# A change to a kernel

A Trainium2 kernel in raw Bass. Each change is traced through the code before it is run; then its result is given, and at the end why.

## The inputs

From the reference program:

~~~python
D_MODEL = 1024
BATCH = 1
SEQ = 256
DEPTH = 1
CHUNK = 64
CONV_DIM = D_MODEL
CONV_WIDTH = 31
GLA_HEADS = 4
GLA_DK = D_MODEL // 2
GLA_DV = D_MODEL
GLA_HK = GLA_DK // GLA_HEADS
GLA_HV = GLA_DV // GLA_HEADS
GATE_RANK = 16
GATE_TAU = 16.0
N_GROUPS = 8
EXPERTS_PER_GROUP = 8
N_EXPERTS = N_GROUPS * EXPERTS_PER_GROUP
TOP_K = 2
D_EXPERT = D_MODEL // 2
MOE_BLOCK = 128
LN_EPS = 1e-5
RMS_EPS = 1e-6
DEEPNORM_ALPHA = (2.0 * DEPTH) ** 0.25
DEEPNORM_BETA = (8.0 * DEPTH) ** -0.25
IN_SPLITS = (CONV_DIM, CONV_DIM, GLA_DK, GLA_DK, GLA_DV, GLA_DV, GATE_RANK, D_MODEL, D_MODEL)
D_IN_PROJ = sum(IN_SPLITS)
N_BRANCH = 4
BRANCH_W = D_MODEL // N_BRANCH
NEG_BIG = -1e30
LOG_FLOOR = 1e-30
HG_HEADS = 4
HG_DK = 128
HG_DV = BRANCH_W // HG_HEADS
POOL_WINDOWS = (2, 4, 8, 16)
POOL_GROUP = BRANCH_W // len(POOL_WINDOWS)
SA_HEADS = 4
SA_DH = BRANCH_W // SA_HEADS
IDX_HEADS = 8
IDX_DH = 64
TOPK_MAX = 256
Q_BLOCK = 128
N_MEM = 256
MEM_HEADS = 4
N_IN = sum(SPLIT_SIZES)
def setup_inputs(seed=0):
    out = dict(first_inputs(seed))
    for name, value in second_inputs(seed + 1).items():
        if name != "x":
            out[name + "_2"] = value
    return out
def setup_inputs(seed=0):
    import zlib
    import numpy as np
    out = dict(_drawn_inputs(seed))
    spreads = {}
    factors = {'b_in': 2.784,
     'conv_b': 3.034,
     'conv_ln_b': 4.501,
     'b_conv_out': 3.788,
     'b_gate_up': 2.757,
     'gla_norm_g': 2.8,
     'b_router_group': 5.668,
     'b_router_expert': 5.751,
     'norm_mem_2': 4.41}
    for name, (base, spread) in spreads.items():
        noise = np.random.default_rng([zlib.crc32(name.encode()), seed]).standard_normal(out[name].shape)
        drawn = base * np.exp(spread * noise) if base else spread * noise
        out[name] = __import__('jax').numpy.asarray(drawn.astype(out[name].dtype))
    for name, factor in factors.items():
        out[name] = (out[name] * factor).astype(out[name].dtype)
    return out
~~~

## The kernel

This version passes the check below. Parts that the changes do not touch are left out, as marked.

~~~python
from contextlib import ExitStack
import numpy as np
import concourse.bass as bass
from concourse import mybir
F32 = mybir.dt.float32
F32R = mybir.dt.float32r
I32 = mybir.dt.int32
ALU = mybir.AluOpType
ACT = mybir.ActivationFunctionType
AX = mybir.AxisListType.X
P = 128
T = 256
TT = T // P
D = 1024
DT = D // P
CHUNK = 64
NC = T // CHUNK
# ... lines 18 to 20 left out
GDK, GDV, RANK = 512, 1024, 16
NG, EPG, NE = 8, 8, 64
# ... lines 23 to 28 left out
HH, HDV = 4, 64
# ... lines 30 to 32 left out
FT = FF // P
# ... lines 34 to 38 left out
SHARED_COLS = 8 * 2048 + (RING - RING2) * SLOT_COLS
# ... lines 40 to 52 left out
CONST_SIZES = dict(ident=P, after=P, before=P, ones=P, j1024=P, j256=P, j64=P, chunk_of=2,
# ... lines 54 to 57 left out
    at, out = 0, {}
# ... lines 59 to 66 left out
CON, NCON = columns(CONST_SIZES)
# ... lines 68 to 72 left out
    put = lambda n, v: c.__setitem__((slice(None), slice(CON[n][0], sum(CON[n]))), v)
# ... lines 74 to 100 left out
    def __init__(self, sem, name):
        self.full = [sem(f"{name}_full{b}") for b in range(8)]
        self.free = [sem(f"{name}_free{b}") for b in range(8)]
        self.uses, self.place, self.turn = [0] * 8, {}, 0
    def take(self, pe, group):
        b = self.turn % 8
        self.turn += 1
        if self.uses[b]:
            pe.wait_ge(self.free[b], self.uses[b])
        self.uses[b] += 1
        self.place[group] = (b, self.uses[b])
        return b
    def wait_full(self, eng, group):
        b, n = self.place[group]
        eng.wait_ge(self.full[b], n)
        return b
    def wait_read(self, eng, group):
        b, n = self.place[group]
        eng.wait_ge(self.free[b], n)
# ... lines 120 to 122 left out
    def __init__(self, sem, name, slabs, places):
        self.slabs, self.places, self.last_group = slabs, dict(zip(slabs, places)), {}
        self.landed = {s: sem(f"{name}_landed{s}") for s in sorted(set(places))}
        self.count, self.before, last = {}, {}, {}
        for s, place in zip(slabs, places):
            self.before[s] = last.get(place)
            before = self.count[last[place]] if place in last else 0
            self.count[s] = before + 16 * (2 if s.startswith("br") else 0 if s == "a0" else 1)
            last[place] = s
    def wait_landed(self, pe, slab):
        pe.wait_ge(self.landed[self.slot(slab)], self.count[slab])
        return self.slot(slab)
    def slot(self, slab):
        return self.places[slab]
    def load(self, sp, banks, slab, dst, src):
        self.wait_free(sp, banks, slab)
        sp.dma_start(dst, src).then_inc(self.landed[self.slot(slab)], 16)
# ... lines 140 to 143 left out
    def __init__(self, eng):
        self.eng, self.count = eng, {}
    def done(self, ins, sem):
        ins.then_inc(sem, 1)
        self.count[sem.name] = self.count.get(sem.name, 0) + 1
        self.eng.wait_ge(sem, self.count[sem.name])
# ... lines 150 to 157 left out
IN_SLABS = ["g0", "a1", "g1", "k", "v0", "v1", "q", "r0", "r1", "ga0", "ga1", "gb0", "gb1"]
# ... lines 159 to 164 left out
class Chip:
    def __init__(self, nc, ctx, d):
        self.nc, self.ctx, self.d = nc, ctx, d
        self.names, self.lines = {}, {}
        sb = lambda name, cols, dt=F32: ctx.enter_context(nc.sbuf_tensor(name, [P, cols], dt))
        with nc.sbuf_tensor("shared", [P, SHARED_COLS], F32) as self.shared:
            pass
        self.parts_of = sb("parts", SHARED_COLS, F32R)
# ... lines 173 to 179 stand in the diff
        self.small = sb("small", GH * NC + GH)
        with nc.sbuf_tensor("rowbuf", [P, DT * T], F32) as self.rowbuf:
            pass
        self.rowbuf_parts = sb("rowbuf_parts", DT * T, F32R)
        self.stats = sb("stats", NSTAT)
        self.rounds_int = sb("rounds_int", 1, I32)
        self.psum = ctx.enter_context(nc.psum_tensor("psum", [P, 8, 512], F32))
        self.banks1 = self.banks2 = Banks(self.sem, "bank")
        self.ring1 = Ring(self.sem, "ring1", SLABS1, [(RING1_FIRST + i) % RING2 for i in range(len(SLABS1))])
        self.ring2 = Ring(self.sem, "ring2", SLABS2, PLACES2)
        self.ring2.before["ff1"] = "o0"
    def sem(self, name):
        if name not in self.names:
            self.names[name] = self.ctx.enter_context(self.nc.semaphore(name))
        return self.names[name]
    def line(self, name, eng):
        return self.lines.setdefault(name, Line(eng))
    def A(self, slot, cols=2048, at=0):
        if slot >= 4:
            a = (slot - 4) * 2048 + at
# ... lines 200 to 205 stand in the diff
        if at >= RING2 * SLOT_COLS:
            a = at - RING2 * SLOT_COLS + 8 * 2048
            return self.shared[:, a:a + cols]
        return self.ring[:, at:at + cols]
    def tiles(self, slot, n, w=T, at=0):
        return self.A(slot, n * w, at).rearrange("p (k t) -> p k t", k=n)
    def c(self, name):
        a, n = CON[name]
        return self.con[:, a:a + n]
# ... lines 215 to 217 left out
    def v(self, name, i=0, n=1):
        a = VEC[name][0] + i
        return self.vec[:, a:a + n]
    def row(self, name, at=0, n=None):
# ... lines 222 to 227 left out
        place = dict(b_out=(self.arena, 2 * 2048 + D), ln1_g=(self.arena, 3 * 2048), ln1_b=(self.arena, 3 * 2048 + D),
                     ln2_g=(self.rowbuf, 0), ln2_b=(self.rowbuf, D), n_mix_post=(self.arena, 3 * 2048),
                     n_ffn_pre=(self.arena, 3 * 2048 + D), n_ffn_post=(self.rowbuf, 0))
        buf, at = place[name]
# ... lines 232 to 238 left out
    def f_low(self, rows=RANK):
# ... lines 240 to 248 left out
    def slab(self, slot, k=DT):
        return self.ring_cols(slot * SLOT_COLS, SLOT_COLS).rearrange("p (k n) -> p k n", k=k)
def pe_group(K, pe, banks, group, weights, acts, out=(slice(0, P), slice(0, T)), bias=None):
    b = banks.take(pe, group)
    o = K.psum[out[0], b, out[1]]
    n = len(weights)
    for k in range(n):
        m = pe.matmul(o, weights[k], acts[k], start=(k == 0), stop=(k == n - 1 and bias is None))
    if bias is not None:
        m = pe.matmul(o, K.con[32:33, CON["ones"][0]:CON["ones"][0] + P], bias, start=False, stop=True)
    m.then_inc(banks.full[b], 1)
def ps_cols(K, b, n):
    return K.psum[:, b, 0:n]
def keep_clocked(K, pe, banks, group, n):
    b = banks.take(pe, group)
    for _ in range(n):
        m = pe.matmul(K.psum[:, b, 0:T], K.c("ident"), K.con[:, CON["after"][0]:CON["after"][0] + T], start=True, stop=True)
    m.then_inc(banks.full[b], 1)
    pe.drain().then_inc(banks.free[b], 1)
def pe_slab_tiles(K, pe, banks, ring, slab, groups, acts, first=0, last=True):
    w = K.slab(ring.wait_landed(pe, slab))
    for m, group in enumerate(groups):
        c = (first + m) * P
        pe_group(K, pe, banks, group, [w[:, k, c:c + P] for k in range(DT)], [acts[:, k, :] for k in range(DT)])
    if last:
        ring.last_group[slab] = groups[-1]
# ... lines 275 to 280 left out
def turn_rows(K, pe, banks, name, rows, t, halves=(0, 1)):
    for half in halves:
# ... lines 283 to 301 left out
        ins = line.eng.tensor_tensor(x[:, m, :], x[:, m, :], K.psum[:, b, 0:T], ALU.subtract)
# ... lines 303 to 307 left out
def three_passes(pe, out, w, x, start, stop):
    pe.matmul(out, w[0], x[0], start=start, stop=False)
    pe.matmul(out, w[0], x[1], start=False, stop=False)
    return pe.matmul(out, w[1], x[0], start=False, stop=stop)
def act_std(K, line, banks, group, out, eps):
    b = banks.wait_full(line.eng, group)
    line.read(line.eng.activation(out, K.psum[:, b, 0:T], ACT.Sqrt, bias=K.c(eps)), banks, group)
def dve_rstd(K, line, banks, group, out):
    banks.wait_read(line.eng, group)
    line.done(line.eng.reciprocal(out, out), K.sem("dve_steps"))
def wide(ap, n):
    p, w = ap.shape
    return ap.unsqueeze(1).to_broadcast([p, n, w])
def upad(K):
    return K.arena[:, 2048:2048 + DT * (T + PAD)].rearrange("p (k t) -> p k t", k=DT)
class InSplit:
    SLABS = ["g0", "a1", "g1", "k", "v0", "v1", "q", "r0", "r1", "ga0", "ga1"]
    ROWS = ("k", "v0", "v1")
    BUFS = 3
    def __init__(self, K):
        self.K = K
        self.x = [K.parts(s).rearrange("p (k t) -> p k t", k=DT) for s in (11, 15)]
        self.units = 4 * len(self.SLABS)
    def unit(self, slab):
        return 4 * self.SLABS.index(slab)
    def part(self, n, low):
        k = 2 if self.SLABS[n // 4] in self.ROWS else DT
        return self.K.parts(12 + n % self.BUFS, 1024, 1024 * low).rearrange("p (k n) -> p k n", k=k)
    def source(self, eng, n):
        slab, i = self.SLABS[n // 4], n % 4
        w = self.K.slab(self.K.ring1.wait_landed(eng, slab))
        return w[:, 2 * i:2 * i + 2, :] if slab in self.ROWS else w[:, :, i * P:(i + 1) * P]
    def wait_read(self, eng, n):
        slab, i = self.SLABS[n // 4], n % 4
        if slab not in self.ROWS:
            name = slab[:-1] if slab[-1] in "01" else slab
            self.K.banks1.wait_full(eng, f"{name}{i + (4 if slab[-1] == '1' else 0)}")
        elif i == 3:
            self.K.banks1.wait_full(eng, f"{slab}_{TT - 1}")
        else:
            eng.wait_ge(self.K.sem("rows_read"), 3 * self.ROWS.index(slab) + i + 1)
    def high(self, L, n):
        src = self.source(L.eng, n)
        if n >= self.BUFS:
            self.wait_read(L.eng, n - self.BUFS)
        L.done(L.eng.activation(self.part(n, 0), src, ACT.Copy), self.K.sem("in_high"))
    def low(self, L, n):
        src = self.source(L.eng, n)
        L.eng.wait_ge(self.K.sem("in_high"), n + 1)
        L.done(L.eng.tensor_tensor(self.part(n, 1), src, self.part(n, 0).bitcast(F32), ALU.subtract),
# ... lines 358 to 363 stand in the diff
    tiles = lambda name, a, n: [f"{name}{m}" for m in range(a, a + n)]
    q = K.tiles(5, GH)
# ... lines 366 to 381 left out
    def slab_tiles(slab, name, a, some=range(4)):
# ... lines 383 to 391 left out
    for slab, name, a in (("g0", "g", 0), ("a1", "a", 4), ("g1", "g", 4)):
# ... lines 393 to 466 left out
    for pair in range(2):
# ... lines 468 to 473 left out
        m.then_inc(B.full[b], 1)
    slab_tiles("ga1", "ga", 4)
    pe.drain().then_inc(S("moe_read0"), FREED)
# ... lines 477 to 483 left out
    pe_group(K, pe, B, "conv_mean", [K.c("j1024")] * DT, [conv[:, j, :] for j in range(DT)])
    pe_slab_tiles(K, pe, B, R, "go1", tiles("go", 4, 2), y, last=False)
# ... lines 486 to 518 stand in the diff
    def logits(t, half):
        group = f"logits{t}"
        b = B.place[group][0] if half else B.take(pe, group)
        B.wait_read(pe, f"turn_x{t}_{half}")
        for k in range(4 * half, 4 * half + 4):
            m = pe.matmul(ps_cols(K, b, NG + NE), V.x[:, k, t * P:(t + 1) * P], V.w_router[:, k, :], start=(k == 0),
# ... lines 525 to 544 stand in the diff
    sg = K.tiles(4, DT)
    def evac(group, out, func, bias=0.0, scale=1.0, rows=slice(0, P), cols=slice(0, T)):
        b = B.wait_full(act, group)
        L.read(act.activation(out, ps[rows, b, cols], func, bias=bias, scale=scale), B, group)
# ... lines 549 to 556 left out
    def softplus():
# ... lines 558 to 560 left out
        flat = K.A(10, TT * GDK)
        L.done(act.activation(flat, K.A(10, TT * GDK, TT * GDK), ACT.Abs), S("soft_steps"))
        L.done(act.activation(flat, flat, ACT.Exp, scale=-1.0), S("soft_steps"))
        L.done(act.activation(flat, flat, ACT.Ln, bias=1.0), S("soft"))
    def outputs(slab, i):
        if slab in ("g0", "g1"):
# ... lines 567 to 582 left out
        elif slab in ("v0", "v1"):
# ... lines 584 to 589 left out
        elif slab in ("r0", "r1"):
            m = i + 4 * int(slab[1])
            evac(f"r{m}", K.tiles(7, DT)[:, m, :], ACT.Silu, bias=K.v("b_r", m))
        elif slab in ("ga0", "ga1"):
# ... lines 594 to 600 left out
    for n in range(split.units + split.BUFS):
        if n < split.units:
            split.high(L, n)
        done = n - split.BUFS
        if done < 0:
            continue
        slab, i = InSplit.SLABS[done // 4], done % 4
# ... lines 608 to 610 left out
        elif slab in ("r0", "r1") and i % 2:
# ... lines 612 to 615 left out
        elif slab == "ga0" and i == 1:
            b = B.wait_full(act, "o_ms")
            L.read(act.activation(K.stat("o_rstd", 0, TT * GH), ps[:, b, 0:TT * GH], ACT.Sqrt, bias=K.c("rms_eps")),
# ... lines 619 to 626 stand in the diff
    act_std(K, L, B, "conv_var", K.rstd(0), "ln_eps")
    act.preload_act_table(ACT.Silu)
    act.wait_ge(S("conv_normed"), 1)
# ... lines 630 to 636 stand in the diff
        L.done(act.activation(K.stat("sd", t), K.stat("mean_var", 2 * t + 1), ACT.Sqrt, bias=K.c("ln_eps")), S("row_sd"))
    def turned_rows(t, half):
        g = f"turn_x{t}_{half}"
# ... lines 640 to 650 stand in the diff
    ps = K.psum
    u = upad(K)
    L.done(dve.memset(K.f_low(RANK + 1), 1.0), S("ones_row"))
# ... lines 654 to 656 left out
    for m in range(DT):
        dve.wait_ge(S("x_high"), m + 1)
# ... lines 659 to 662 left out
    taps, tap, after, turn = S("taps"), [0] * DT, [0] * DT, [0]
# ... lines 664 to 729 left out
        done = n - split.BUFS
# ... lines 731 to 742 left out
        elif n in (30, 32, 34, 36):
            next_state((n - 30) // 2)
        elif n in (39, 40):
# ... lines 746 to 759 left out
    ga, gb, m8 = K.tiles(8, DT), K.tiles(9, DT), K.tiles(2, DT)
    def gate_gla(m):
        b = B.wait_full(dve, f"go{m}")
        B.wait_read(dve, f"gb{m}")
        L.read(dve.tensor_tensor(gb[:, m, :], ps[:, b, 0:T], gb[:, m, :], ALU.mult), B, f"go{m}")
    def gate_conv(m):
        b = B.wait_full(dve, f"co{m}")
        B.wait_read(dve, f"ga{m}")
# ... lines 768 to 775 stand in the diff
    for m in (4, 5):
# ... lines 777 to 804 stand in the diff
            for t in range(TT):
                L.done(dve.scalar_tensor_tensor(x1[:, t, :], x1[:, t, :], ALPHA1, K.gain("b_out"), ALU.mult, ALU.add),
# ... lines 807 to 812 stand in the diff
        b = B.wait_full(dve, g)
        L.read(dve.tensor_tensor(x1[:, t, cols], ps[:, b, :], x1[:, t, cols], ALU.add), B, g)
        L.done(dve.bn_stats(K.stat("bn", 12 * t + 6 * s, 6), x1[:, t, cols]), S("dve_steps"))
    def gathered(t):
        L.done(dve.bn_aggr(K.stat("mean_var", 2 * t, 2), K.stat("bn", 12 * t, 12)), S("ln1_stats"))
# ... lines 818 to 820 left out
        L.done(dve.tensor_scalar(K.stat("part", t), K.stat("mean_var", 2 * t), K.stat("rstd", t), -1.0, ALU.mult, ALU.mult),
               S("dve_steps"))
        L.done(dve.scalar_tensor_tensor(W.logits[:, t, :], W.router_const[:, 0:NG + NE], K.stat("part", t),
                                        W.router_const[:, NG + NE:], ALU.mult, ALU.add), S("dve_steps"))
    def centred(t):
        B.wait_full(dve, f"turn_x{t}_1")
        L.done(dve.scalar_tensor_tensor(x1[:, t, :], x1[:, t, :], K.stat("mean_var", 2 * t), K.gain("ln1_g"),
                                        ALU.subtract, ALU.mult), S("dve_steps"))
    def logits(t):
# ... lines 830 to 847 stand in the diff
def scaled_rows(K, L, t):
    x1 = K.tiles(1, TT, D)
    L.done(L.eng.scalar_tensor_tensor(x1[:, t, :], x1[:, t, :], K.stat("rstd", t), K.gain("ln1_b"), ALU.mult, ALU.add),
           K.sem("x1"))
def block1_sp(K, sp):
    S, R, d = K.sem, K.ring1, K.d
# ... lines 854 to 858 left out
        cols = slice(1024 * half, 1024 * half + 1024)
# ... lines 860 to 866 left out
    def load(slab):
        if slab in IN_SLABS:
            src = d["w_in"][IN_SLABS.index(slab)]
        else:
            w = dict(co="w_conv_out", go="w_gla_out", wo="w_out")[slab[:2]]
            src = d[w][int(slab[2])]
        before = R.before[slab]
        if before in InSplit.SLABS:
# ... lines 875 to 881 left out
    for slab in SLABS1[2:-4]:
        load(slab)
    sp.wait_ge(S("o_squares"), 1)
    sp.dma_start(moe_views(K).w_router, d["w_router"].rearrange("(k p) n -> p k n", p=P)).then_inc(S("router_in"), 16)
    sp.dma_start(K.A(5, NG + NE, 1610)[32:33, :], d["rows"][:, ROW["b_rt"][0]:NROW]).then_inc(S("router_in"), 16)
    sp.wait_ge(S("gla_conv"), GLA_CONV["gla_in"])
    K.banks1.wait_full(sp, "ga7")
    sp.dma_start(K.tiles(10, DT), d["mem"].rearrange("(k p) t -> p k t", p=P)).then_inc(S("second_in"), 16)
# ... lines 890 to 897 stand in the diff
    sp.dma_start(K.tiles(1, TT, D), d["x_rows"].rearrange("(t p) n -> p t n", p=P)).then_inc(S("x_rows_in"), 16)
    load("wo1")
    sp.wait_ge(S("conv_act"), DT)
    for name in ("ln1_g", "ln1_b"):
        K.load_gain(sp, name)
def load_params(K, eng):
    S, d = K.sem, K.d
    eng.dma_start(K.vec[:, :], d["vecs"]).then_inc(S("params_in"), 16)
    eng.dma_start(K.con[:, :], d["consts"]).then_inc(S("params_in"), 16)
    eng.dma_start(K.rowbuf[32:33, 0:NROW], d["rows"]).then_inc(S("params_in"), 16)
    eng.dma_start(K.w_gate_up(), d["w_gate_up"]).then_inc(S("params_in"), 16)
CUTS = 2
SLAB_COLS = 2 * SLOT_COLS
SLABS3 = [(name, cut) for name in ("w1", "w3", "w2") for cut in range(CUTS)]
RSLABS = 4
PAIR = 2
# ... lines 914 to 920 stand in the diff
        x_rows = K.tiles(1, TT, D)
        total = K.tiles(2, TT, D)
# ... lines 923 to 929 left out
        w_router = K.tiles(5, DT, NG + NE)
        place = K.tiles(5, TT, NE, 576)
        weight = K.tiles(5, TT, NE, 704)
        chosen = K.tiles(5, TT, NE, 832)
    return V
class MoeRing:
    EXTRA = {1: 0}
    def __init__(self, K):
        self.K = K
    def turn(self, i, first=False):
        return i - (sum(e < i for e in self.EXTRA) if first else len(self.EXTRA))
    def slab(self, t, k):
        place = PLACES[t % RSLABS]
        if place >= RING:
            cols = self.K.A(6 + 2 * (place - RING), SLAB_COLS)
        else:
            cols = self.K.ring_cols(place * SLOT_COLS, SLAB_COLS)
        return cols.rearrange("p (e k n) -> p e k n", e=QUAD, k=k)
    def quarters(self):
        K = self.K
# ... lines 950 to 960 left out
    def wait_landed(self, eng, n, t):
        eng.wait_ge(self.landed(t), n * (16 * USES) + 16 * (t // RSLABS + 1))
    def wait_passed(self, eng, n, i):
        t = self.turn(i)
        eng.wait_ge(self.passed(t), n * USES + t // RSLABS + FREED + 1)
# ... lines 966 to 972 stand in the diff
             out=(slice(0, P), slice(0, NE)))
    pe_group(K, pe, B, "chose", [K.c("ones"), K.c("ones")], [V.chosen[:, 0, :], V.chosen[:, 1, :]],
# ... lines 975 to 978 left out
    def quad(pair, half, first=False):
        n = pair * PAIR + half
        pe.wait_ge(S("sel_built"), n * 4 + 2)
        if first and half == 0:
            pe.wait_ge(S("x1"), TT)
        else:
            pe.wait_ge(S("total_added"), n * 4)
        def pick(a, b):
# ... lines 987 to 996 left out
        for name, bank in zip(("w1", "w3"), MOE_BANK["up"]):
# ... lines 998 to 1021 left out
        bank = MOE_BANK["turn_sel"]
# ... lines 1023 to 1063 left out
    for half in range(PAIR):
# ... lines 1065 to 1068 left out
        for half in range(PAIR):
            quad(pair, half)
    pe.drain().then_inc(S("moe_over"), 1)
def moe_act(K, act):
    S, ps, B, L = K.sem, K.psum, K.banks1, K.line("act", act)
    V = moe_views(K)
    W = router_views(K)
    act.wait_ge(S("group_below"), 1)
    for t in range(TT):
        L.done(act.activation(W.gexp[:, t, :], W.logits[:, t, 0:NG], ACT.Exp, bias=W.group_max[:, t:t + 1],
                              accum_out=W.gsum[:, t:t + 1]), S("group_exp"))
# ... lines 1080 to 1085 stand in the diff
    L.done(act.activation(W.over, W.over, ACT.Copy, accum_out=W.count), S("rounds_counted"))
    ring, bound = MoeRing(K), act.alloc_register("act_rounds")
    last_of = lambda half, name: ring.index(half, name, CUTS - 1)
    def quad(pair, half):
        n = pair * PAIR + half
        act.wait_ge(S("picked"), n * 2 + 2)
        act.activation(K.A(3, 512, 512), ps[:, MOE_BANK["pick"][1], :], ACT.Copy).then_inc(S("picked_act"), 1)
# ... lines 1093 to 1129 left out
def router_views(K):
    class W:
        logits = K.tiles(5, TT, NG + NE, 960)
        group8 = K.tiles(5, TT, 8, 1104)
        group_max = K.A(5, TT, 1120)
        gexp = K.tiles(5, TT, NG, 1122)
        gsum = K.A(5, TT, 1138)
# ... lines 1137 to 1139 left out
        top8 = K.tiles(5, TT, 8, 1300)
        expert8 = K.tiles(5, TT, 8, 1316)
        expert_max = K.A(5, TT, 1332)
        work = K.tiles(5, TT, NE, 1334)
        eexp = K.tiles(5, TT, NE, 1462)
        sums = K.A(5, TT, 1590)
# ... lines 1146 to 1151 stand in the diff
    return W
def last(ap, n):
    p, a = ap.shape
    return ap.unsqueeze(2).to_broadcast([p, a, n])
def moe_dve(K, dve):
    S, ps, B, L = K.sem, K.psum, K.banks1, K.line("dve", dve)
    V, W = moe_views(K), router_views(K)
    step = S("dve_steps")
    tt = lambda out, a, b, op: L.done(dve.tensor_tensor(out, a, b, op), step)
    ts = lambda out, a, s1, s2, op0, op1=None: L.done(
        dve.tensor_scalar(out, a, s1, s2, op0, op1) if op1 is not None else dve.tensor_scalar(out, a, s1, None, op0), step)
    peak = lambda out, a, op=ALU.max: L.done(dve.tensor_reduce(out, a, AX, op), step)
# ... lines 1164 to 1176 left out
    L.done(dve.tensor_copy(W.expert8[:, :, 0:2], W.top8[:, :, 0:2]), step)
    for t in range(TT):
        L.done(dve.match_replace(W.work[:, t, :], W.expert8[:, t, :], W.masked[:, t, :], NO_VALUE), step)
# ... lines 1180 to 1192 stand in the diff
               B, f"before{t}")
    b = B.wait_full(dve, "chose")
    L.read(dve.tensor_reduce(W.most, ps[:, b, 0:NE], AX, ALU.max), B, "chose")
# ... lines 1196 to 1198 left out
    def quad(pair, r, q, half):
        n = pair * PAIR + half
        first = q * (PAIR * QUAD) + half * QUAD
        if half == 0:
            dve.wait_ge(S("round_moved"), r + 1)
        for t in range(TT):
# ... lines 1205 to 1210 stand in the diff
        dve.wait_ge(S("picked"), n * 2 + 1)
        dve.tensor_copy(K.A(3, 512), ps[:, MOE_BANK["pick"][0], :]).then_inc(S("picked_dve"), 1)
# ... lines 1213 to 1217 left out
        dve.tensor_tensor(V.hidden, V.hidden, ps[:, MOE_BANK["up"][1], :], ALU.mult).then_inc(S("gated"), 1)
        dve.wait_ge(S("down0"), n + 1)
        dve.tensor_copy(K.A(4, 512, 1024), ps[:, MOE_BANK["down"][0], :]).then_inc(S("y_dve"), 1)
        dve.wait_ge(S("total_ready"), 1)
        for j, bank in enumerate(MOE_BANK["put"]):
            dve.wait_ge(S("put"), n * 4 + j + 1)
            part = V.total[:, j % TT, 512 * (j // TT):512 * (j // TT) + 512]
# ... lines 1225 to 1233 left out
    for half in range(2):
# ... lines 1235 to 1239 left out
    def inverse(t, of, sem):
        dve.wait_ge(S("row_sd"), ROW_SD[of] + t + 1)
        L.done(dve.reciprocal(K.stat("rstd", t), K.stat("sd", t)), sem)
    def scaled(t):
# ... lines 1244 to 1252 left out
    scaled(1)
    inverse(1, "pre", step)
# ... lines 1255 to 1266 stand in the diff
    i %= PAIR * len(SLABS3)
    name, cut = SLABS3[i % len(SLABS3)]
    sp.wait_ge(ring.passed(t), pair * USES + t // RSLABS + FREED)
    sp.sem_inc(S("set_wanted"), 1)
    dst = ring.slab(t, 1).rearrange("p e k n -> p k (e n)")
    src = d[name].rearrange("s p n -> p s n")[:, bass.ds(first + (i // len(SLABS3) * CUTS + cut), 1), :]
    if not final:
        sp.dma_start(dst, src).then_inc(ring.landed(t), 16)
# ... lines 1275 to 1278 left out
    for piece in range(4):
        h = slice(SLAB_COLS // 4 * piece, SLAB_COLS // 4 * piece + SLAB_COLS // 4)
        sp.dma_start(dst[:, :, h], src[:, :, h]).then_inc(S(f"w2_piece{piece}") if piece else ring.landed(t), 16)
def moe_load_extra(K, sp, n):
    name, cut = SLABS3[1]
    sp.dma_start(MoeRing(K).quarters()[n], K.d[name][cut, :, 2048 * n:2048 * n + 2048]).then_inc(K.sem("extra_landed"), 16)
def moe_sp(K, sp):
    S, ring = K.sem, MoeRing(K)
    load = lambda *args, **kinds: moe_load(K, sp, *args, **kinds)
    ahead = RSLABS + len(ring.EXTRA)
# ... lines 1289 to 1296 stand in the diff
    sp.wait_ge(S("rounds_known"), 1)
    rounds = sp.value_load(K.rounds_int[0:1, 0:1], min_val=1, max_val=ROUNDS)
    pairs = NQ // PAIR
    whole = PAIR * len(SLABS3)
# ... lines 1301 to 1312 left out
    half = 32 >> n
# ... lines 1314 to 1317 left out
        half = lambda s, h: K.tiles(s, HH, T, 1024 * h)
# ... lines 1319 to 1334 left out
        self.least, self.sums = self.stat(8, 2 * AH), self.stat(24, 2 * AH)
# ... lines 1336 to 1338 left out
        self.mem = K.tiles(10, DT)
# ... lines 1340 to 1346 left out
    UNITS = ([("z1", i, f"hf{i}") for i in range(4)] + [("z2", 2 + i, f"hg{i}") for i in range(2)]
             + [("z2", i, "hi1") for i in range(2)] + [("z3", i, g) for i, g in enumerate(("pz0", "pz1", "sq0", "sq1"))]
             + [("z4", i, g) for i, g in ((1, "iq0"), (2, "iq1"), (3, "iq2"), (0, "sk"))]
             + [("z5", i, g) for i, g in enumerate(("iq3", "ik", "mq0", "mq1"))]
             + [(f"gate{g}_{half}", i, f"gate{g}_{2 * half + i // 2}") for g, half in
                ((1, 0), (1, 1), (3, 0), (3, 1), (0, 0), (0, 1), (2, 0), (2, 1)) for i in range(4)]
             + [("o0", i, None) for i in range(4)])
    DEPTH = 4
    def __init__(self, K):
        self.K = K
        whole = lambda a: a.rearrange("p (k t) -> p k t", k=DT)
        self.u = whole(K.parts(13)), whole(K.rowbuf_parts[:, :])
        self.highs = K.ring_parts[HIGHS][:, :].rearrange("p (k n) -> p k n", k=DT)
    def of(self, slab):
        return [n for n, u in enumerate(self.UNITS) if u[0] == slab]
    def part(self, n, low):
        slab, i, _ = self.UNITS[n]
        if not low:
            return self.highs[:, :, n % self.DEPTH * P:(n % self.DEPTH + 1) * P]
        return self.K.ring_parts[self.K.ring2.slot(slab)][:, :].rearrange("p (k n) -> p k n", k=DT)[:, :, i * P:(i + 1) * P]
    def high(self, L, n):
        slab, i, _ = self.UNITS[n]
        src = self.K.slab(self.K.ring2.wait_landed(L.eng, slab))[:, :, i * P:(i + 1) * P]
        if n >= self.DEPTH:
            self.K.banks2.wait_full(L.eng, self.UNITS[n - self.DEPTH][2])
        L.done(L.eng.activation(self.part(n, 0), src, ACT.Copy), self.K.sem("mid_high"))
    def low(self, L, n):
        slab, i, _ = self.UNITS[n]
        src = self.K.slab(self.K.ring2.slot(slab))[:, :, i * P:(i + 1) * P]
        L.eng.wait_ge(self.K.sem("mid_high"), n + 1)
        L.done(L.eng.tensor_tensor(self.part(n, 1), src, self.part(n, 0).bitcast(F32), ALU.subtract),
               self.K.sem("mid_low"))
UNITS_UP, UNITS = 2 * FT, 3 * FT
PART_BUFS = 4
CROSS_BUFS = 2
class Split:
    def __init__(self, K):
        self.K = K
        whole = lambda s, n, at=0: K.parts(s, n * T, at).rearrange("p (k t) -> p k t", k=n)
# ... lines 1386 to 1388 left out
        self.both = K.parts(4, 2 * DT * T).rearrange("p (a k t) -> p k a t", a=2, k=DT)
# ... lines 1390 to 1392 left out
    def part(self, n, low):
        return self.K.parts(12 + n % PART_BUFS, 1024, 1024 * low)
    def source(self, eng, n):
        K, R = self.K, self.K.ring2
# ... lines 1397 to 1403 left out
    def high(self, L, n):
        K, B, before = self.K, self.K.banks2, n - PART_BUFS
        src = self.source(L.eng, n)
        if before >= UNITS_UP:
            L.eng.wait_ge(K.sem("down_read"), before - UNITS_UP + 1)
        elif before >= 0:
            B.wait_full(L.eng, f"ff{before}")
        L.done(L.eng.activation(self.shaped(n, 0), src, ACT.Copy), K.sem("unit_high"))
    def low(self, L, n):
        K = self.K
        src = self.source(L.eng, n)
        L.eng.wait_ge(K.sem("unit_high"), n + 1)
        L.done(L.eng.tensor_tensor(self.shaped(n, 1), src, self.shaped(n, 0).bitcast(F32), ALU.subtract),
               K.sem("unit_low"))
def second_pe(K, pe):
    B, R, S, ps = K.banks2, K.ring2, K.sem, K.psum
    V = Views2(K)
# ... lines 1421 to 1448 left out
    def split_tiles(slab, some=range(4)):
# ... lines 1450 to 1463 left out
        R.last_group[slab] = group
# ... lines 1465 to 1509 left out
        R.last_group[slab] = f"br{i}_{PAIRS - 1}"
# ... lines 1511 to 1648 left out
    sp = Split(K)
# ... lines 1650 to 1661 left out
    down = {(t, half): B.take(pe, f"dn{t}_{half}") for t in range(TT) for half in range(2)}
# ... lines 1663 to 1911 left out
    def lows(a, b):
        for n in range(a, b):
            mid.low(L, n)
# ... lines 1915 to 2203 left out
    def load(slab, src, k=DT):
        view = K.slab(R.slot(slab), k)
        R.load(sp, B, slab, view[:, 0:src.shape[1], 0:src.shape[2]], src)
# ... lines 2207 to 2363 left out
~~~

## The check

Each version is built for the chip and then run in the instruction-level simulator with its race detector on. The run must end, and the outputs must be finite and agree with the reference within bounds. A version can fail by a data race, a semaphore race, a deadlock, NaN or inf, wrong values, a read of memory that it has not written, or a refusal by the build. The simulator fills memory that was never written with NaN and refuses most reads of bytes that still belong to an earlier tile.

## Change 1, to the kernel above

~~~diff
--- before.py
+++ after.py
@@ -173,7 +173,9 @@
         with nc.sbuf_tensor("ring", [P, RING2 * SLOT_COLS], F32) as self.ring:
             pass
         self.ring_parts = [sb(f"ring_parts{i}", SLOT_COLS, F32R) for i in range(RING2)]
-        self.arena = sb("arena", 4 * 2048)
+        with nc.sbuf_tensor("arena", [P, 4 * 2048], F32) as self.arena:
+            pass
+        self.arena_parts = sb("arena_parts", 4 * 2048, F32R)
         self.con = sb("con", NCON)
         self.vec = sb("vec", NVEC)
         self.wf = sb("wf", DT * RANK)
@@ -200,6 +202,8 @@
             return self.shared[:, a:a + cols]
         return self.arena[:, slot * 2048 + at:slot * 2048 + at + cols]
     def parts(self, slot, cols=2048, at=0):
+        if slot < 4:
+            return self.arena_parts[:, slot * 2048 + at:slot * 2048 + at + cols]
         a = (slot - 4) * 2048 + at
         return self.parts_of[:, a:a + cols]
     def ring_cols(self, at, cols):
@@ -358,6 +362,44 @@
                self.K.sem("in_low"))
     def wait_low(self, eng, n):
         eng.wait_ge(self.K.sem("in_low"), n + 1)
+class EndSplit:
+    UNITS, CONV = 16, 8
+    READ, FIRST = 3 * len(InSplit.ROWS), 4 * len(InSplit.SLABS)
+    def __init__(self, K):
+        self.K = K
+        whole = lambda slot: K.parts(slot).rearrange("p (k t) -> p k t", k=DT)
+        self.cu, self.m8 = (whole(11), whole(4)), (whole(0), whole(2))
+    def slab(self, n):
+        return ("co0", "co1", "wo0", "wo1")[n // 4]
+    def cut(self, ap, n):
+        i = n % 4
+        return ap[:, :, i * P:(i + 1) * P] if n < self.CONV else ap[:, 2 * i:2 * i + 2, :]
+    def part(self, n, low):
+        K, i = self.K, n % 4
+        if low:
+            return self.cut(K.ring_parts[K.ring1.slot(self.slab(n))][:, :].rearrange("p (k n) -> p k n", k=DT), n)
+        if i < 2:
+            flat = K.rowbuf_parts[:, 1024 * i:1024 * i + 1024]
+        else:
+            flat = K.parts(7 if n < self.CONV else 11, 1024, 1024 * (i - 2))
+        return flat.rearrange("p (k n) -> p k n", k=DT if n < self.CONV else 2)
+    def high(self, L, n):
+        K, B = self.K, self.K.banks1
+        src = self.cut(K.slab(K.ring1.wait_landed(L.eng, self.slab(n))), n)
+        if n in (2, 3):
+            B.wait_full(L.eng, "go7")
+        elif n in (10, 11):
+            B.wait_full(L.eng, "co7")
+        elif 4 <= n < 10:
+            B.wait_full(L.eng, f"co{n - 4}")
+        elif n >= 12:
+            L.eng.wait_ge(K.sem("rows_read"), self.READ + n - 11)
+        L.done(L.eng.activation(self.part(n, 0), src, ACT.Copy), K.sem("in_high"))
+    def low(self, L, n):
+        K = self.K
+        src = self.cut(K.slab(K.ring1.slot(self.slab(n))), n)
+        L.eng.wait_ge(K.sem("in_high"), self.FIRST + n + 1)
+        L.done(L.eng.tensor_tensor(self.part(n, 1), src, self.part(n, 0).bitcast(F32), ALU.subtract), K.sem("in_low"))
 def block1_pe(K, pe):
     B, R, S = K.banks1, K.ring1, K.sem
     x = K.tiles(0, DT)
@@ -486,33 +528,35 @@
     pe.wait_ge(S("conv_squares"), 1)
     pe_group(K, pe, B, "conv_var", [K.c("j1024")] * DT, [squares[:, j, :] for j in range(DT)])
     pe_slab_tiles(K, pe, B, R, "go1", tiles("go", 6, 2), y, first=2)
-    pe.wait_ge(S("mem_squares"), 1)
-    pe_group(K, pe, B, "mem_ms", [K.c("j1024")] * DT, [K.tiles(6, DT)[:, j, :] for j in range(DT)])
-    pe.wait_ge(S("conv_act"), DT)
-    cu = K.tiles(4, DT)
-    for s in range(2):
-        pe_slab_tiles(K, pe, B, R, f"co{s}", tiles("co", 4 * s, 4), cu)
+    end = EndSplit(K)
+    for n in range(EndSplit.CONV):
+        b = B.take(pe, f"co{n}")
+        pe.wait_ge(S("in_low"), end.FIRST + n + 1)
+        w = end.part(n, 0), end.part(n, 1)
+        for j in range(DT):
+            if n == 0:
+                pe.wait_ge(S("x_low"), DT + j + 1)
+            ins = three_passes(pe, K.psum[:, b, 0:T], [p[:, j, :] for p in w], [p[:, j, :] for p in end.cu], j == 0,
+                               j == DT - 1)
+        ins.then_inc(B.full[b], 1)
     for i in (1, 2):
         pe.drain().then_inc(S(f"moe_read{i}"), FREED)
-    W = router_views(K)
-    ones_row = K.con[32:33, CON["ones"][0]:CON["ones"][0] + P]
-    pe.wait_ge(S("router_sums"), 2)
-    b = B.take(pe, "router_const")
-    pe.matmul(ps_cols(K, b, 2 * (NG + NE)), K.c("ones"), W.column_sums, start=True, stop=False)
-    pe.matmul(K.psum[:, b, NG + NE:2 * (NG + NE)], ones_row, K.A(5, NG + NE, 1610)[32:33, :], start=False, stop=True)\
-      .then_inc(B.full[b], 1)
-    m8, V, rows = K.tiles(2, DT), moe_views(K), K.tiles(1, TT, D)
-    def project(t, s, k0=0, k1=DT):
-        w = K.slab(R.wait_landed(pe, f"wo{s}"))
+    W, V, rows = router_views(K), moe_views(K), K.tiles(1, TT, D)
+    def project(t, s, i):
+        n = EndSplit.CONV + 4 * s + i
         group = f"wo{t}_{s}"
-        b = B.take(pe, group) if k0 == 0 else B.place[group][0]
-        for j in range(k0, k1):
+        b = B.take(pe, group) if i == 0 else B.place[group][0]
+        pe.wait_ge(S("in_low"), end.FIRST + n + 1)
+        w = end.part(n, 0), end.part(n, 1)
+        for j in range(2):
+            k = 2 * i + j
             if s == t == 0:
-                pe.wait_ge(S("merged1"), j + 1)
-            ins = pe.matmul(K.psum[:, b, :], m8[:, j, t * P:(t + 1) * P], w[:, j, :], start=(j == 0), stop=(j == DT - 1))
-        if k1 == DT:
+                pe.wait_ge(S("x_low"), 2 * DT + k + 1)
+            ins = three_passes(pe, K.psum[:, b, :], [p[:, k, t * P:(t + 1) * P] for p in end.m8], [p[:, j, :] for p in w],
+                               k == 0, k == DT - 1)
+        if i == 3:
             ins.then_inc(B.full[b], 1)
-        R.last_group[f"wo{s}"] = group
+        return ins
     def turn(t, half):
         B.wait_read(pe, f"wo{t}_{half}")
         turn_rows(K, pe, B, "turn_x", rows, t, (half,))
@@ -525,20 +569,38 @@
                           stop=(k == DT - 1))
         if half:
             m.then_inc(B.full[b], 1)
-    project(0, 0)
-    project(0, 1)
-    turn(0, 0)
-    project(1, 0)
-    turn(0, 1)
-    project(1, 1, 0, 4)
+    for i in range(4):
+        project(0, 0, i)
+        ins = project(1, 0, i)
+        if i < 3:
+            ins.then_inc(S("rows_read"), 1)
+        else:
+            pe.drain().then_inc(S("rows_read"), 1)
+    R.last_group["wo0"], R.last_group["wo1"] = "wo1_0", "wo1_1"
+    for i in range(4):
+        project(0, 1, i)
+    pe.wait_ge(S("router_sums"), 3)
+    b = B.take(pe, "router_const")
+    pe.matmul(ps_cols(K, b, 2 * (NG + NE)), K.c("ones"), W.column_sums, start=True, stop=True).then_inc(B.full[b], 1)
+    for i in range(2):
+        project(1, 1, i)
+    for half in range(2):
+        turn(0, half)
+    for i in (2, 3):
+        project(1, 1, i)
+    pe.drain().then_inc(S("moe_read3"), FREED)
     turn(1, 0)
     logits(0, 0)
     logits(0, 1)
-    project(1, 1, 4, DT)
-    pe.drain().then_inc(S("moe_read3"), FREED)
+    turn(1, 1)
     logits(1, 0)
-    turn(1, 1)
     logits(1, 1)
+    b = B.take(pe, "mem_ms")
+    for k in range(DT):
+        if k % 4 == 0:
+            pe.wait_ge(S("mem_squares"), k // 4 + 1)
+        m = pe.matmul(K.psum[:, b, 0:T], K.c("j1024"), K.tiles(2, DT)[:, k, :], start=(k == 0), stop=(k == DT - 1))
+    m.then_inc(B.full[b], 1)
 def block1_act(K, act):
     B, S, L = K.banks1, K.sem, K.line("act", act)
     ps = K.psum
@@ -619,8 +681,9 @@
                    B, "o_ms")
     for m in range(DT):
         evac(f"gb{m}", K.tiles(9, DT)[:, m, :], ACT.Sigmoid, bias=K.v("b_gb", m))
-    act.wait_ge(S("second_in"), 16)
-    L.done(act.activation(K.A(6), K.A(10), ACT.Square), S("mem_squares"))
+    end = EndSplit(K)
+    for n in (0, 1):
+        end.high(L, n)
     act.preload_act_table(ACT.Sqrt)
     act.wait_ge(S("gla_conv"), GLA_CONV["conv_centred"])
     L.done(act.activation(K.A(1), K.A(3), ACT.Square), S("conv_squares"))
@@ -630,7 +693,16 @@
     for m in range(DT):
         L.done(act.activation(K.tiles(4, DT)[:, m, :], K.tiles(3, DT)[:, m, :], ACT.Silu,
                               bias=K.v("cln_b", m), scale=K.v("cln_g", m)), S("conv_act"))
-    act_std(K, L, B, "mem_ms", K.A(5, T, 1756), "rms_eps")
+    act.preload_act_table(ACT.Sqrt)
+    for n in (2, 3):
+        end.high(L, n)
+    for m in range(DT):
+        if m + 4 < 10:
+            end.high(L, m + 4)
+        act.wait_ge(S("merged1"), m + 1)
+        L.done(act.activation(end.m8[0][:, m, :], K.tiles(2, DT)[:, m, :], ACT.Copy), S("x_high"))
+    for n in range(10, EndSplit.UNITS):
+        end.high(L, n)
     x1 = K.tiles(0, DT)
     def row_sd(t):
         act.wait_ge(S("ln1_stats"), t + 1)
@@ -640,11 +712,19 @@
         B.wait_full(act, g)
         L.read(act.activation(x1[:, 4 * half:4 * half + 4, t * P:(t + 1) * P], turned(K, B, "turn_x", t, half), ACT.Copy),
                B, g)
+    def mem_squares(half):
+        cols = slice(1024 * half, 1024 * half + 1024)
+        L.done(act.activation(K.A(2)[:, cols], K.A(10)[:, cols], ACT.Square), S("mem_squares"))
     row_sd(0)
-    for t in range(TT):
-        for half in range(2):
-            turned_rows(t, half)
+    for half in range(2):
+        turned_rows(0, half)
+    act.wait_ge(S("second_in"), 16)
+    act.wait_ge(S("moe_read3"), FREED)
+    turned_rows(1, 0)
+    mem_squares(0)
+    turned_rows(1, 1)
     row_sd(1)
+    mem_squares(1)
     act.preload_act_table(ACT.Exp)
 def block1_dve(K, dve):
     B, S, L = K.banks1, K.sem, K.line("dve", dve)
@@ -768,8 +848,25 @@
         L.read(dve.scalar_tensor_tensor(ga[:, m, :], ps[:, b, 0:T], K.v("b_co", m), ga[:, m, :], ALU.add, ALU.mult),
                B, f"co{m}")
         L.done(dve.tensor_tensor(m8[:, m, :], ga[:, m, :], gb[:, m, :], ALU.add), S("merged1"))
+    x1, W, V, end = K.tiles(1, TT, D), router_views(K), moe_views(K), EndSplit(K)
+    cu = K.tiles(4, DT)
+    def lows(a, b):
+        for n in range(a, b):
+            end.low(L, n)
+    def act_parts(m):
+        dve.wait_ge(S("conv_act"), m + 1)
+        L.done(dve.tensor_copy(end.cu[0][:, m, :], cu[:, m, :]), S("dve_steps"))
+        L.done(dve.tensor_tensor(end.cu[1][:, m, :], cu[:, m, :], end.cu[0][:, m, :].bitcast(F32), ALU.subtract), S("x_low"))
+    def merged_low(m):
+        dve.wait_ge(S("x_high"), DT + m + 1)
+        L.done(dve.tensor_tensor(end.m8[1][:, m, :], m8[:, m, :], end.m8[0][:, m, :].bitcast(F32), ALU.subtract), S("x_low"))
+    def router_sums(name, scaled, out):
+        gain = last(K.v(name, 0, DT), NG + NE)
+        L.done(dve.tensor_tensor(scaled, V.w_router, gain, ALU.mult), S("dve_steps"))
+        L.done(dve.tensor_reduce(out, scaled.rearrange("p k n -> p n k"), AX, ALU.add), S("router_sums"))
     for m in range(4):
         gate_gla(m)
+    lows(0, 2)
     b = B.wait_full(dve, "conv_mean")
     L.read(dve.tensor_tensor(conv, conv, wide(ps[:, b, 0:T], DT), ALU.subtract), B, "conv_mean")
     dve.sem_inc(S("gla_conv"), 1)
@@ -777,28 +874,17 @@
         gate_gla(m)
     dve_rstd(K, L, B, "conv_var", K.rstd(0))
     L.done(dve.tensor_tensor(conv, conv, wide(K.rstd(0), DT), ALU.mult), S("conv_normed"))
-    for m in (6, 7):
-        gate_gla(m)
-    x1, W = K.tiles(1, TT, D), router_views(K)
-    mem, mem_rstd = K.tiles(10, DT), K.A(5, T, 1756)
-    V = moe_views(K)
-    def router_sums(name, scaled, out):
-        gain = last(K.v(name, 0, DT), NG + NE)
-        L.done(dve.tensor_tensor(scaled, V.w_router, gain, ALU.mult), S("dve_steps"))
-        L.done(dve.tensor_reduce(out, scaled.rearrange("p k n -> p n k"), AX, ALU.add), S("router_sums"))
+    gate_gla(6)
+    for m in range(DT):
+        act_parts(m)
+    gate_gla(7)
+    lows(2, 4)
     for m in range(DT):
         gate_conv(m)
-        if m == 1:
-            dve.wait_ge(S("router_in"), 32)
-            router_sums("ln1_shift", W.scaled, W.column_sums[:, NG + NE:])
-        elif m == 2:
-            router_sums("ln1_gain", V.w_router, W.column_sums[:, 0:NG + NE])
-        if m == 0:
-            dve_rstd(K, L, B, "mem_ms", mem_rstd)
-        else:
-            for j in (m - 1,) if m < DT - 1 else (m - 1, m):
-                L.done(dve.scalar_tensor_tensor(mem[:, j, :], mem[:, j, :], K.v("n_mem", j), mem_rstd, ALU.mult,
-                                                ALU.mult), S("mem_normed"))
+        if m + 4 < 10:
+            lows(m + 4, m + 5)
+        if m:
+            merged_low(m - 1)
         if m == 3:
             dve.wait_ge(S("x_rows_in"), 16)
             K.wait_gain(dve, "ln1_b")
@@ -807,6 +893,15 @@
                        S("dve_steps"))
             for a in (W.group8, W.expert8):
                 L.done(dve.memset(a, NO_VALUE), S("dve_steps"))
+    merged_low(DT - 1)
+    lows(10, 13)
+    dve.wait_ge(S("router_in"), 32)
+    router_sums("ln1_shift", W.scaled, W.column_sums[:, NG + NE:])
+    b_rt = W.column_sums[32:33, NG + NE:]
+    L.done(dve.tensor_tensor(b_rt, b_rt, K.A(5, NG + NE, 1610)[32:33, :], ALU.add), S("router_sums"))
+    lows(13, 14)
+    router_sums("ln1_gain", V.w_router, W.column_sums[:, 0:NG + NE])
+    lows(14, 15)
     def add_out(t, s):
         cols = slice(512 * s, 512 * s + 512)
         g = f"wo{t}_{s}"
@@ -830,18 +925,19 @@
         b = B.wait_full(dve, f"logits{t}")
         L.read(dve.scalar_tensor_tensor(W.logits[:, t, :], ps[:, b, 0:NG + NE], K.stat("rstd", t), W.logits[:, t, :],
                                         ALU.mult, ALU.add), B, f"logits{t}")
+    add_out(0, 0)
+    lows(15, 16)
+    add_out(1, 0)
+    add_out(0, 1)
+    gathered(0)
     b = B.wait_full(dve, "router_const")
     L.read(dve.tensor_copy(W.router_const, ps[:, b, 0:2 * (NG + NE)]), B, "router_const")
-    add_out(0, 0)
-    add_out(0, 1)
-    gathered(0)
     logit_shift(0)
-    add_out(1, 0)
     centred(0)
     scaled_rows(K, L, 0)
-    logits(0)
     add_out(1, 1)
     gathered(1)
+    logits(0)
     centred(1)
     logit_shift(1)
     logits(1)
@@ -890,8 +986,6 @@
     K.load_gain(sp, "b_out")
     load("co0")
     moe_load(K, sp, 0, 0, 0, True)
-    for n in (0, 1):
-        moe_load_extra(K, sp, n)
     for slab in ("co1", "wo0"):
         load(slab)
     K.banks1.wait_full(sp, "conv_var")
@@ -914,7 +1008,7 @@
 USES = PAIR * len(SLABS3) // RSLABS
 FREED = 2
 PLACES = (4, 2, 6, 0)
-MOE_BANK = dict(pick=(6, 7), turn_sel=3, up=(4, 5), turn_h=0, down=(1, 2), put=(6, 7, 4, 5))
+MOE_BANK = dict(pick=(5, 6), turn_sel=2, up=(3, 4), turn_h=7, down=(0, 1), put=(5, 6, 3, 4))
 def moe_views(K):
     class V:
         x = K.tiles(0, DT)
@@ -966,7 +1060,7 @@
 def moe_pe(K, pe):
     S, ps, B = K.sem, K.psum, K.banks1
     V = moe_views(K)
-    keep_clocked(K, pe, B, "clocked1", 9)
+    B.wait_read(pe, "mem_ms")
     pe.wait_ge(S("chosen"), 1)
     pe_group(K, pe, B, "before0", [K.c("before")], [V.chosen[:, 0, :]], out=(slice(0, P), slice(0, NE)))
     pe_group(K, pe, B, "before1", [K.c("ones"), K.c("before")], [V.chosen[:, 0, :], V.chosen[:, 1, :]],
@@ -1080,6 +1174,11 @@
     act.wait_ge(S("expert_below"), 1)
     for t in range(TT):
         L.done(act.activation(W.eexp[:, t, :], W.masked[:, t, :], ACT.Exp, bias=W.expert_max[:, t:t + 1]), S("expert_exp"))
+    for t in range(TT):
+        L.done(act.activation(W.top2_exp[:, t, :], W.top8[:, t, 0:2], ACT.Exp, bias=W.expert_max[:, t:t + 1],
+                              accum_out=W.sums[:, t:t + 1]), S("expert_exp"))
+    act.preload_act_table(ACT.Sqrt)
+    act_std(K, L, B, "mem_ms", K.A(5, T, 1756), "rms_eps")
     act.wait_ge(S("x1"), TT)
     L.done(act.activation(K.A(2), K.A(1), ACT.Copy, scale=ALPHA1), S("total_ready"))
     act.wait_ge(S("over"), 1)
@@ -1146,6 +1245,7 @@
         most = K.A(5, 1, 1592)
         over = K.A(5, ROUNDS, 1594)
         count = K.A(5, 1, 1602)
+        top2_exp = K.tiles(5, TT, 2, 1604)
         scaled = K.tiles(5, DT, NG + NE, 576)
         column_sums = K.A(5, 2 * (NG + NE), 1152)
         router_const = K.A(5, 2 * (NG + NE), 1334)
@@ -1180,13 +1280,6 @@
     ts(V.chosen, W.work, 0.5 * NO_VALUE, None, ALU.is_gt)
     dve.sem_inc(S("chosen"), 1)
     scaled_rows(K, L, 1)
-    dve.wait_ge(S("expert_exp"), TT)
-    tt(W.eexp, W.eexp, V.chosen, ALU.mult)
-    peak(W.sums, W.eexp, ALU.add)
-    dve.wait_ge(S("group_exp"), TT)
-    tt(W.sums, W.sums, W.gsum, ALU.mult)
-    L.done(dve.reciprocal(W.sums, W.sums), step)
-    tt(V.weight, W.eexp, last(W.sums, NE), ALU.mult)
     for t in range(TT):
         b = B.wait_full(dve, f"before{t}")
         L.read(dve.scalar_tensor_tensor(V.place[:, t, :], ps[:, b, 0:NE], 1.0, V.chosen[:, t, :], ALU.add, ALU.mult),
@@ -1205,6 +1298,7 @@
             dve.tensor_tensor(by_slot(V.sel[:, t, :]), wide(K.c("slot_iota"), QUAD),
                               last(V.place[:, t, bass.ds(first, QUAD)], SLOTS), ALU.is_equal).then_inc(S("sel_built"), 1)
         dve.wait_ge(S("sel_built"), n * 4 + 2)
+        dve.wait_ge(S("weighted"), 1)
         for t in range(TT):
             dve.tensor_tensor(by_slot(V.wsel[:, t, :]), by_slot(V.sel[:, t, :]),
                               last(V.weight[:, t, bass.ds(first, QUAD)], SLOTS), ALU.mult).then_inc(S("sel_built"), 1)
@@ -1255,12 +1349,31 @@
     L.done(dve.tensor_scalar(u_rows[:, 1, :], x2[:, 1, :], K.stat("rstd", 1), None, ALU.mult), S("u_rows1"))
 def moe_pool(K, pool):
     S, B, W, L = K.sem, K.banks1, router_views(K), K.line("pool", pool)
-    step = S("pool_steps")
+    step, V = S("pool_steps"), moe_views(K)
+    pool.wait_ge(S("group_exp"), TT)
+    pool.wait_ge(S("expert_exp"), 2 * TT)
+    L.done(pool.tensor_tensor(W.sums, W.sums, W.gsum, ALU.mult), step)
+    L.done(pool.tensor_scalar(W.group_max, K.c("ones")[:, 0:TT], -1.0, None, ALU.mult), step)
+    def inverse(out, a, error):
+        L.done(pool.tensor_tensor(out, a, W.group_max[:, 0:1].to_broadcast(list(a.shape)), ALU.pow), step)
+        L.done(pool.tensor_tensor(error, a, out, ALU.mult), step)
+        L.done(pool.tensor_scalar(error, error, -1.0, 2.0, ALU.mult, ALU.add), step)
+        L.done(pool.tensor_tensor(out, out, error, ALU.mult), step)
+    inverse(W.gsum, W.sums, W.top2_exp[:, :, 0])
+    pool.wait_ge(S("chosen"), 1)
+    L.done(pool.tensor_tensor(W.eexp, W.eexp, V.chosen, ALU.mult), step)
+    L.done(pool.tensor_tensor(V.weight, W.eexp, last(W.gsum, NE), ALU.mult), S("weighted"))
     B.wait_read(pool, "chose")
     L.done(pool.tensor_scalar(W.over, K.c("rounds"), W.most, None, ALU.is_lt), S("over"))
     pool.wait_ge(S("rounds_counted"), 1)
     L.done(pool.tensor_copy(K.rounds_int[:, :], W.count), step)
     pool.sem_inc(S("rounds_known"), 1)
+    mem = K.tiles(10, DT)
+    B.wait_read(pool, "mem_ms")
+    inverse(K.A(5, T), K.A(5, T, 1756), K.A(5, T, 256))
+    L.done(pool.tensor_tensor(mem, mem, wide(K.A(5, T), DT), ALU.mult), step)
+    for j in range(DT):
+        L.done(pool.tensor_scalar(mem[:, j, :], mem[:, j, :], K.v("n_mem", j), None, ALU.mult), S("mem_normed"))
 def moe_load(K, sp, i, first, pair, start=False, final=False):
     S, d, ring = K.sem, K.d, MoeRing(K)
     t = ring.turn(i, start)
@@ -1289,8 +1402,11 @@
     load(2, 0, 0, True)
     moe_load_extra(K, sp, 2)
     sp.wait_ge(S("merged1"), DT)
-    for i in (3, 4):
-        load(i, 0, 0, True)
+    load(3, 0, 0, True)
+    sp.wait_ge(S("moe_read3"), FREED)
+    for n in (0, 1):
+        moe_load_extra(K, sp, n)
+    load(4, 0, 0, True)
     for t in range(TT):
         K.banks1.wait_full(sp, f"logits{t}")
     moe_load_extra(K, sp, 3)
~~~

### Trace

1. Hunks in order:
 - `arena` gains an F32R alias `arena_parts`, and `parts(slot<4)` uses it.
 - `EndSplit` splits co0, co1, wo0 and wo1 into high and low parts over 16 units.
 - PE: co and wo use `three_passes`, `rows_read` gains four increments, `router_const` loses its bias matmul, and `mem_ms` moves to the end on slot 2.
 - ACT: `end.high`, copies of m8 into slot 0, `mem_squares` in two halves.
 - DVE: lows, `act_parts`, `merged_low`, and later router sums with b_rt added in row 32.
 - SP: extras 0 and 1 move behind `moe_read3`.
 - `MOE_BANK` is rotated by one, and `clocked1` becomes a wait.
 - ACT makes `top2_exp`. Pool takes over the weights and mem normalisation.

2. Alias. `arena` is opened, released, and followed at once by `arena_parts` of the same 8192 fp32 columns, the form used for `shared`/`parts_of`. Both names cover the same bytes, and SBUF does not grow.

3. Buffers of high parts. Units 0 and 1 use rowbuf 0..2047 and units 2 and 3 use slot 7, after `wait_full("go7")`. Unit 4 reuses unit 0's bytes and waits for co0; unit 7 waits for co3; unit 8 waits for co4; unit 9 for co5. Units 10 and 11 go to slot 11, which holds `cu[0]`, and wait for co7, its last reader. Unit 12 waits for `rows_read >= 9+1`, unit 15 for 13. PE adds one after each i of wo0: three on `project(1,0,i)`, the fourth on a drain. TensorE completes matmuls in order, so t=0's read is covered too. The counts agree with `READ = 9`, two fewer than none: InSplit contributes three per row slab, i = 0, 1, 2, so 9.

4. Correction of wording in step 3: the InSplit total is exactly 3*3 = 9, and nothing is subtracted. FIRST = 4*11 = 44 matches the InSplit unit count for `in_high` and `in_low`.

5. Low parts overwrite the weight slab in its ring slot. `low` waits for `in_high >= 44+n+1`, so the high copy has read that cut; the subtraction then goes elementwise in place. PE waits for `in_low` before each unit. co0's low units are in its slot and no other unit shares a cut.

6. Activations. `act_parts(m)` waits `conv_act`, copies cu to slot 11, then subtracts in slot 4 in place. Could slot 11 still be read as InSplit's x? DVE has already waited for `conv_mean`, issued on PE after ga1; in-order completion closes it. PE waits `x_low >= 8+j+1`. For m8, ACT copies to slot 0 after `merged1`, DVE subtracts in slot 2 after `x_high >= 8+m+1`, and PE waits `16+k+1`.

7. b_out lies in slot 2 columns 1024.., the bytes of m8[4..7]. It is read at m == 3, before `gate_conv(4)` writes there. Unharmed.

8. Deadlock in the co loop? m=0: co0 needs low(0); ACT high(4) waits co0; DVE gate_conv(0), then low(4). m=4: high(8) waits co4, which needs low(4), already done. At m=5, high(9) waits co5, which needs low(5), done at m=1. m=7: no high; `merged_low(6)` needs x_high 15, which ACT gives after merged1 7. Then `lows(10,13)` needs high(12), needing rows_read 10, needing lows 8 and both t of i=0 only. It advances. `lows(15,16)` sits behind `add_out(0,0)`, which needs only units 8..11.

9. Later order. PE: wo0_0/wo1_0, wo0_1, router_const (waits router_sums 3: shift, b_rt add, gain), half of wo1_1, turns of t=0. DVE: add_out(0,0), (1,0), (0,1), gathered(0), router_const. `centred(0)` needs turn_x0_1, issued before the rest of wo1_1. No cycle. Bank reuse, by index from co0 = 0: logits0 (16) waits for wo0_0's read, turn1_1 (17) for wo1_0, mem_ms (19) for router_const, before0 (20) for wo1_1. All those reads precede.

10. Slot 0 writes while PE still reads m8 highs. `turned_rows(0,half)` writes columns 0..127 of each k; the outstanding `project(1,1,2..3)` reads columns 128..255. `turned_rows(1,0)` comes after `act.wait_ge(S("moe_read3"), FREED)`, a drain after the last project. `mem_squares` into slot 2 is behind the same wait. Closed.

11. b_rt. The ones matmul sums over all partitions, so adding b_rt to row 32 of `column_sums[72:]` adds it once. Both inputs start at partition 32, so quadrants match. Row 1610..1681 was loaded under `router_in`.

12. Slot 5 offsets. `scaled` spans 576..1151, while `group8` is 1104..1119. At m == 3 group8 is set to NO_VALUE, and only afterwards does `router_sums("ln1_shift", W.scaled, ...)` write 576..1151. The fill is lost; the old order had it at m == 1. Does it matter? The uses of group8 are in left-out lines. If they parallel expert8, the max goes to column 0 and a match_replace compares logits with the other seven values; finite products of w_router and ln1_shift would have to equal a logit exactly to change anything. A use that reduces over group8 would go wrong. Same engine with waits, so no race. This stays an open risk, probably harmless. expert8 at 1316 is outside scaled.

13. `top2_exp` 1604..1607 lies between count (1602) and b_rt (1610). ACT reads top8 after `expert_below`; the place where top8 is written is left out. If expert_max derives from it, that is ordered.

14. Banks. One take fewer (clocked1) and mem_ms still once: everything after shifts by -1 mod 8. 6,7→5,6; 3→2; 4,5→3,4; 0→7; 1,2→0,1. Consistent.

15. Pool. It waits `group_exp` 2 and `expert_exp` 4 before overwriting group_max with -1. Operands are SBUF only, and every dependent instruction waits through L.done. Newton: out*(2-a*out) is right. weight = eexp*chosen/(sums*gsum), as before. DVE waits `weighted` before wsel. K.A(5) 0..511 overwrites w_router; Pool waits for mem_ms's read, which follows PE's logits in order. Whether a hidden MoE view lies at 0..511 cannot be seen. mem gets eight `mem_normed` increments, the same number as before.

16. SP. Extras 0 and 1 wait for moe_read3, after the last reads of slot 11 and rowbuf. `load(3)` follows merged1 8, so co is over. PE's `wait_read("mem_ms")` needs ACT, which needs DVE's expert_below, which needs only logits. No cycle. co0/co1 no longer set `last_group`, but the printed loads after them are only wo0 and wo1, loaded over older slabs.

17. Weighing: no certain fault. The lost group8 fill is the main danger (wrong values), then unseen views in slot 5 (race). The riskiest new access otherwise is slot 0 under m8's highs, closed by the column split and `moe_read3`. A pass is forecast.

Verdict before the run: it passes the check (chance of passing: 70 in 100).

### Result

The version passed the check. It also gave the right result on a Trainium2 chip.

## Why change 1 passed

A near version failed with a data race:

~~~text
PsumBankConflict: PSUM bank conflict (core 0): PE WRITE(psum) and the earlier Activation READ(psum) both use PSUM bank 4, partitions 0-31, and nothing orders them: the earlier instruction is Activation instruction #158 and engine PE is only synchronized with Activation instructions through #157.
Prior Instruction I-6003 : ACT Activation wait:S[bank_full4]>=13 out=[dt.float32@shared_set+3804:[[24576, 128], [1, 256]]] in=[dt.float32@psum_set+2048:[[4096, 128], [1, 256]], dt.float32@con_set+931:[[940, 128], [1, 1]], 1, 0] func=ActivationFunctionType.Sqrt  update:S[bank_free4]++1
[cut]
~~~

From that version to this one:

~~~diff
--- before.py
+++ after.py
@@ -1009,5 +1009,5 @@
 FREED = 2
 PLACES = (4, 2, 6, 0)
-MOE_BANK = dict(pick=(6, 7), turn_sel=3, up=(4, 5), turn_h=0, down=(1, 2), put=(6, 7, 4, 5))
+MOE_BANK = dict(pick=(5, 6), turn_sel=2, up=(3, 4), turn_h=7, down=(0, 1), put=(5, 6, 3, 4))
 def moe_views(K):
     class V:
@@ -1061,4 +1061,5 @@
     S, ps, B = K.sem, K.psum, K.banks1
     V = moe_views(K)
+    B.wait_read(pe, "mem_ms")
     pe.wait_ge(S("chosen"), 1)
     pe_group(K, pe, B, "before0", [K.c("before")], [V.chosen[:, 0, :]], out=(slice(0, P), slice(0, NE)))
@@ -1354,8 +1355,13 @@
     L.done(pool.tensor_tensor(W.sums, W.sums, W.gsum, ALU.mult), step)
     L.done(pool.tensor_scalar(W.group_max, K.c("ones")[:, 0:TT], -1.0, None, ALU.mult), step)
-    L.done(pool.tensor_tensor(W.sums, W.sums, W.group_max, ALU.pow), step)
+    def inverse(out, a, error):
+        L.done(pool.tensor_tensor(out, a, W.group_max[:, 0:1].to_broadcast(list(a.shape)), ALU.pow), step)
+        L.done(pool.tensor_tensor(error, a, out, ALU.mult), step)
+        L.done(pool.tensor_scalar(error, error, -1.0, 2.0, ALU.mult, ALU.add), step)
+        L.done(pool.tensor_tensor(out, out, error, ALU.mult), step)
+    inverse(W.gsum, W.sums, W.top2_exp[:, :, 0])
     pool.wait_ge(S("chosen"), 1)
     L.done(pool.tensor_tensor(W.eexp, W.eexp, V.chosen, ALU.mult), step)
-    L.done(pool.tensor_tensor(V.weight, W.eexp, last(W.sums, NE), ALU.mult), S("weighted"))
+    L.done(pool.tensor_tensor(V.weight, W.eexp, last(W.gsum, NE), ALU.mult), S("weighted"))
     B.wait_read(pool, "chose")
     L.done(pool.tensor_scalar(W.over, K.c("rounds"), W.most, None, ALU.is_lt), S("over"))
@@ -1365,6 +1371,6 @@
     mem = K.tiles(10, DT)
     B.wait_read(pool, "mem_ms")
-    L.done(pool.tensor_tensor(K.A(5, T, 1756), K.A(5, T, 1756), W.group_max[:, 0:1].to_broadcast([P, T]), ALU.pow), step)
-    L.done(pool.tensor_tensor(mem, mem, wide(K.A(5, T, 1756), DT), ALU.mult), step)
+    inverse(K.A(5, T), K.A(5, T, 1756), K.A(5, T, 256))
+    L.done(pool.tensor_tensor(mem, mem, wide(K.A(5, T), DT), ALU.mult), step)
     for j in range(DT):
         L.done(pool.tensor_scalar(mem[:, j, :], mem[:, j, :], K.v("n_mem", j), None, ALU.mult), S("mem_normed"))
~~~

The easiest place to break is PSUM bank 4 between `mem_ms` and the expert loop. In `moe_act`, the Sqrt over `mem_ms` now comes after the expert exponentials, while `moe_pe` addresses banks by the fixed numbers of `MOE_BANK`, outside `Banks.take` and its wait for a free bank.

The near version's message shows the danger. Activation #158 is a Sqrt reading `psum_set+2048`, which is 4*512, bank 4. It writes `shared_set+3804`, which is 2048+1756, the `mem_ms` output. PE then writes bank 4 while synchronized with Activation only through #157. The PE instruction is not named; with `up=(4, 5)` it is likely the first `up` product.

This version adds `B.wait_read(pe, "mem_ms")` before any product of `moe_pe`, so PE waits for the increment of `bank_free4` which that read makes. Whether the rotation alone would also remove the pair cannot be told: `up=(3, 4)` still contains bank 4, now for the `w3` product, and the waits before that product are left out (not run). It follows the removed `clocked1` take, so `before0`, `before1` and `chose` lie in banks 5, 6 and 7.

The rule is in the message, and the Trainium skill's PSUM page agrees: two engines on one bank and quadrant need ordering, and a collision on the chip is an error. In the kernel before the change, ACT read `mem_ms` in `block1_act`, after the `conv_act` loop and before `row_sd(0)`, and DVE used the result between its `gate_conv` calls.

The trace in hindsight. No step closed the real risk. Step 14 recounts the rotation correctly but never asks who still reads bank 4. Step 16 cites `wait_read("mem_ms")` only to exclude a cycle, and step 17 ranks slot 0 as the riskiest access instead.

Step 3 is false in "two fewer than none": three `rows_read` increments for each of three slabs give exactly 9, as step 4 corrects. The bank reuse in step 9 recounts correctly.

Step 12 is right that `scaled` (576..1151) covers `group8` (1104..1119) after its fill. That the loss is harmless was a guess over left-out lines; the passes show right results for the inputs run, no more. Steps 13 and 15 also left open the writer of `top8` and hidden views at 0..511; the race detector reported neither.

To carry over. When a PSUM read is moved later and following code uses fixed bank numbers outside the bank allocator, find the bank of that read and the wait that orders it before the first fixed-number write there.
